# Ordering of the Vector engine's gain multiplies against the Scalar engine's squares on shared PSUM banks, with a shifted schedule for the first expert normalisation

A Trainium2 kernel in raw Bass, reviewed for correctness before it was run.

## The reference

~~~python
import jax, jax.numpy as jnp
from jax import lax
import numpy as np
import math
D_MODEL = 1024
BATCH = 1
SEQ = 256
DEPTH = 1
CONV_W = D_MODEL
CONV_K = 3
M_HEADS = 8
M_V = D_MODEL
M_DV = M_V // M_HEADS
M_DK = M_DV // 2
M_QK = M_HEADS * M_DK
QK_CONV_K = 4
CHUNK = 64
P_HEADS = 8
N_KEYS = 128
N_EXPERTS = N_KEYS * N_KEYS
P_TOPK = 16
P_DQ = 256
P_DKH = P_DQ // 2
P_BLOCK = 128
EPS = 1e-6
_IN_SIZES = (CONV_W, CONV_W, CONV_W, M_QK, M_QK, M_V, M_V, M_HEADS, M_HEADS, D_MODEL, D_MODEL)
IN_WIDTH = sum(_IN_SIZES)
SPLIT_IDX = tuple(int(s) for s in np.cumsum(_IN_SIZES)[:-1])
def rms_norm(x, w):
    xf = x.astype(jnp.float32)
    y = xf * lax.rsqrt(jnp.mean(xf * xf, axis=-1, keepdims=True) + EPS)
    return (y * w.astype(jnp.float32)).astype(x.dtype)
def modulate(h, shift, scale):
    return h * (1 + scale[:, None, :]) + shift[:, None, :]
def causal_dwconv(u, w):
    K = w.shape[0]
    S = u.shape[1]
    up = jnp.pad(u, ((0, 0), (K - 1, 0), (0, 0)))
    return sum(up[:, j:j + S] * w[j] for j in range(K))
def mlstm_chunkwise(q, k, v, i_pre, f_pre):
    B, H, S, DK = q.shape
    DV = v.shape[-1]
    NC = S // CHUNK
    q = q * (DK ** -0.5)
    logf = jax.nn.log_sigmoid(f_pre)
    def chunks(t):
        return jnp.moveaxis(t.reshape(B, H, NC, CHUNK, *t.shape[3:]), 2, 0)
    xs = (chunks(q), chunks(k), chunks(v), chunks(i_pre), chunks(logf))
    mask = jnp.tril(jnp.ones((CHUNK, CHUNK), dtype=bool))
    def step(carry, inp):
        C, n, m = carry
        qb, kb, vb, ib, lfb = inp
        b = jnp.cumsum(lfb, axis=-1)
        dlog = b[..., :, None] - b[..., None, :] + ib[..., None, :]
        dlog = jnp.where(mask, dlog, -jnp.inf)
        inter = b + m[..., None]
        m_t = jnp.maximum(inter, jnp.max(dlog, axis=-1))
        w_ts = jnp.exp(dlog - m_t[..., None])
        s_qk = jnp.einsum('bhtd,bhsd->bhts', qb, kb) * w_ts
        a_inter = jnp.exp(inter - m_t)
        num = jnp.einsum('bhts,bhsv->bhtv', s_qk, vb) + a_inter[..., None] * jnp.einsum('bhtd,bhdv->bhtv', qb, C)
        den = jnp.sum(s_qk, axis=-1) + a_inter * jnp.einsum('bhtd,bhd->bht', qb, n)
        h = num / jnp.maximum(jnp.abs(den), jnp.exp(-m_t))[..., None]
        b_last = b[..., -1]
        g = b_last[..., None] - b + ib
        m_new = jnp.maximum(b_last + m, jnp.max(g, axis=-1))
        decay = jnp.exp(b_last + m - m_new)
        ws = jnp.exp(g - m_new[..., None])
        C_new = decay[..., None, None] * C + jnp.einsum('bhs,bhsd,bhsv->bhdv', ws, kb, vb)
        n_new = decay[..., None] * n + jnp.einsum('bhs,bhsd->bhd', ws, kb)
        return (C_new, n_new, m_new), h
    init = (jnp.zeros((B, H, DK, DV), jnp.float32), jnp.zeros((B, H, DK), jnp.float32), jnp.zeros((B, H), jnp.float32))
    _, hs = lax.scan(step, init, xs)
    return jnp.moveaxis(hs, 0, 2).reshape(B, H, S, DV)
def token_mixer(h, w_in, conv_a_w, conv_qk_w, b_igate, b_fgate, mh_norm_w, w_branch_a, w_branch_m, w_out):
    B, S, _ = h.shape
    proj = h @ w_in
    c_gate, b_gate, x_in, q, k, v, o, i_pre, f_pre, ga, gm = jnp.split(proj, SPLIT_IDX, axis=-1)
    ya = b_gate * causal_dwconv(c_gate * x_in, conv_a_w)
    qk = jax.nn.silu(causal_dwconv(jnp.concatenate([q, k], axis=-1), conv_qk_w))
    q, k = jnp.split(qk, 2, axis=-1)
    def to_heads(t, d):
        return t.reshape(B, S, M_HEADS, d).transpose(0, 2, 1, 3).astype(jnp.float32)
    ig = (i_pre + b_igate).transpose(0, 2, 1).astype(jnp.float32)
    fg = (f_pre + b_fgate).transpose(0, 2, 1).astype(jnp.float32)
    hm = mlstm_chunkwise(to_heads(q, M_DK), to_heads(k, M_DK), to_heads(v, M_DV), ig, fg)
    hm = hm * lax.rsqrt(jnp.mean(hm * hm, axis=-1, keepdims=True) + EPS)
    hm = hm.transpose(0, 2, 1, 3).reshape(B, S, M_V) * mh_norm_w.astype(jnp.float32)
    ym = jax.nn.sigmoid(o) * hm.astype(h.dtype)
    mix = jax.nn.sigmoid(ga) * (ya @ w_branch_a) + jax.nn.sigmoid(gm) * (ym @ w_branch_m)
    return mix @ w_out
def peer(h, wq, subkeys, u, v):
    B, S, D = h.shape
    T = B * S
    ht = h.reshape(T, D)
    q = (ht @ wq).reshape(T, P_HEADS, 2, P_DKH)
    s = jnp.einsum('thcd,hcnd->thcn', q, subkeys).astype(jnp.float32)
    s1, i1 = lax.top_k(s[:, :, 0], P_TOPK)
    s2, i2 = lax.top_k(s[:, :, 1], P_TOPK)
    cand = (s1[..., :, None] + s2[..., None, :]).reshape(T, P_HEADS, P_TOPK * P_TOPK)
    sc, ci = lax.top_k(cand, P_TOPK)
    e = jnp.take_along_axis(i1, ci // P_TOPK, axis=-1) * N_KEYS + jnp.take_along_axis(i2, ci % P_TOPK, axis=-1)
    g = jax.nn.softmax(sc, axis=-1)
    nb = T // P_BLOCK
    def block(args):
        hb, eb, gb = args
        ub = jnp.take(u, eb, axis=0)
        z = jnp.einsum('thkd,td->thk', ub, hb)
        a = (jax.nn.gelu(z.astype(jnp.float32)) * gb).astype(hb.dtype)
        return jnp.einsum('thk,thkd->td', a, jnp.take(v, eb, axis=0))
    out = lax.map(block, (ht.reshape(nb, P_BLOCK, D), e.reshape(nb, P_BLOCK, P_HEADS, P_TOPK), g.reshape(nb, P_BLOCK, P_HEADS, P_TOPK)))
    return out.reshape(B, S, D).astype(h.dtype)
def first_inputs(seed: int = 0) -> dict:
    key = jax.random.key(seed)
    ks = jax.random.split(key, 24)
    L, D = DEPTH, D_MODEL
    def nrm(k, shape, scale):
        return jax.random.normal(k, shape, jnp.float32) * scale
    return {
        "x": nrm(ks[0], (BATCH, SEQ, D), 1.0),
        "c": nrm(ks[1], (BATCH, D), 1.0),
        "w_ada": nrm(ks[2], (L, D, 6 * D), 0.2 * D ** -0.5),
        "b_ada": nrm(ks[3], (L, 6 * D), 0.02),
        "norm1_pre": 1.0 + nrm(ks[4], (L, D), 0.05),
        "norm1_post": 1.0 + nrm(ks[5], (L, D), 0.05),
        "w_in": nrm(ks[6], (L, D, IN_WIDTH), D ** -0.5),
        "conv_a_w": nrm(ks[7], (L, CONV_K, CONV_W), CONV_K ** -0.5),
        "conv_qk_w": nrm(ks[8], (L, QK_CONV_K, 2 * M_QK), QK_CONV_K ** -0.5),
        "b_igate": nrm(ks[9], (L, M_HEADS), 0.1),
        "b_fgate": jnp.linspace(3.0, 6.0, M_HEADS, dtype=jnp.float32)[None, :] + nrm(ks[10], (L, M_HEADS), 0.1),
        "mh_norm_w": 1.0 + nrm(ks[11], (L, M_V), 0.05),
        "w_branch_a": nrm(ks[12], (L, CONV_W, D), CONV_W ** -0.5),
        "w_branch_m": nrm(ks[13], (L, M_V, D), M_V ** -0.5),
        "w_out": nrm(ks[14], (L, D, D), D ** -0.5),
        "norm2_pre": 1.0 + nrm(ks[15], (L, D), 0.05),
        "norm2_post": 1.0 + nrm(ks[16], (L, D), 0.05),
        "peer_wq": nrm(ks[17], (L, D, P_HEADS * P_DQ), D ** -0.5),
        "peer_subkeys": nrm(ks[18], (L, P_HEADS, 2, N_KEYS, P_DKH), P_DKH ** -0.5),
        "peer_u": nrm(ks[19], (L, N_EXPERTS, D), D ** -0.5),
        "peer_v": nrm(ks[20], (L, N_EXPERTS, D), D ** -0.5),
    }
def first_block(x, c, w_ada, b_ada, norm1_pre, norm1_post, w_in, conv_a_w, conv_qk_w, b_igate, b_fgate, mh_norm_w, w_branch_a, w_branch_m, w_out, norm2_pre, norm2_post, peer_wq, peer_subkeys, peer_u, peer_v):
    for l in range(DEPTH):
        ada = jax.nn.silu(c) @ w_ada[l] + b_ada[l]
        sh1, sc1, g1, sh2, sc2, g2 = jnp.split(ada, 6, axis=-1)
        h = modulate(rms_norm(x, norm1_pre[l]), sh1, sc1)
        y = token_mixer(h, w_in[l], conv_a_w[l], conv_qk_w[l], b_igate[l], b_fgate[l], mh_norm_w[l], w_branch_a[l], w_branch_m[l], w_out[l])
        x = x + g1[:, None, :] * rms_norm(y, norm1_post[l])
        h = modulate(rms_norm(x, norm2_pre[l]), sh2, sc2)
        y = peer(h, peer_wq[l], peer_subkeys[l], peer_u[l], peer_v[l])
        x = x + g2[:, None, :] * rms_norm(y, norm2_post[l])
    return x
HEAD_DIM = 64
N_ATTN_HEADS = 8
ATTN_WIDTH = N_ATTN_HEADS * HEAD_DIM
LRU_WIDTH = D_MODEL - ATTN_WIDTH
N_LRU_BLOCKS = 8
LRU_BLOCK = LRU_WIDTH // N_LRU_BLOCKS
MIX_WIDTH = ATTN_WIDTH + LRU_WIDTH
IN_WIDTH_2 = 3 * ATTN_WIDTH + 2 * LRU_WIDTH
CONV_WIDTH = 4
LRU_C = 8.0
D_FF = 4 * D_MODEL
BLOCK_Q = 128
def rms_norm_2(x, g):
    xf = x.astype(jnp.float32)
    y = xf * lax.rsqrt(jnp.mean(xf * xf, axis=-1, keepdims=True) + EPS)
    return (y * g.astype(jnp.float32)).astype(x.dtype)
def causal_depthwise_conv(u, w, b):
    S = u.shape[1]
    up = jnp.pad(u, ((0, 0), (CONV_WIDTH - 1, 0), (0, 0)))
    out = b
    for k in range(CONV_WIDTH):
        out = out + up[:, k:k + S] * w[k]
    return out
def _linear_rec_combine(left, right):
    a1, b1 = left
    a2, b2 = right
    return a1 * a2, a2 * b1 + b2
def rg_lru(u, w_rg, b_rg, w_ig, b_ig, lam):
    B, S, _ = u.shape
    ub = u.reshape(B, S, N_LRU_BLOCKS, LRU_BLOCK)
    r = jax.nn.sigmoid(jnp.einsum('bsnc,ncd->bsnd', ub, w_rg) + b_rg.reshape(N_LRU_BLOCKS, LRU_BLOCK))
    i = jax.nn.sigmoid(jnp.einsum('bsnc,ncd->bsnd', ub, w_ig) + b_ig.reshape(N_LRU_BLOCKS, LRU_BLOCK))
    r = r.reshape(B, S, LRU_WIDTH).astype(jnp.float32)
    i = i.reshape(B, S, LRU_WIDTH).astype(jnp.float32)
    log_a = -LRU_C * r * jax.nn.softplus(-lam.astype(jnp.float32))
    a = jnp.exp(log_a)
    mult = jnp.sqrt(-jnp.expm1(2.0 * log_a))
    bterm = mult * (i * u.astype(jnp.float32))
    _, h = lax.associative_scan(_linear_rec_combine, (a, bterm), axis=1)
    return h.astype(u.dtype)
def stick_breaking_attention(q, k, v):
    S = q.shape[1]
    scale = 1.0 / math.sqrt(HEAD_DIM)
    qf = q.astype(jnp.float32)
    kf = k.astype(jnp.float32)
    vf = v.astype(jnp.float32)
    outs = []
    for blk in range(S // BLOCK_Q):
        q0 = blk * BLOCK_Q
        end = q0 + BLOCK_Q
        z = jnp.einsum('bqhd,bkhd->bhqk', qf[:, q0:end], kf[:, :end]) * scale
        qpos = q0 + jnp.arange(BLOCK_Q)[:, None]
        kpos = jnp.arange(end)[None, :]
        mask = kpos < qpos
        log_one_minus = jnp.where(mask, jax.nn.log_sigmoid(-z), 0.0)
        suffix = lax.cumsum(log_one_minus, axis=3, reverse=True) - log_one_minus
        log_w = jax.nn.log_sigmoid(z) + suffix
        w = jnp.where(mask, jnp.exp(log_w), 0.0)
        outs.append(jnp.einsum('bhqk,bkhd->bqhd', w, vf[:, :end]))
    return jnp.concatenate(outs, axis=1).astype(v.dtype)
def hybrid_mixer(h, w_in, conv_w, conv_b, w_rg, b_rg, w_ig, b_ig, lam, q_norm_g, k_norm_g, w_out):
    B, S, _ = h.shape
    proj = h @ w_in
    q, k, v, xl, gl = jnp.split(proj, [ATTN_WIDTH, 2 * ATTN_WIDTH, 3 * ATTN_WIDTH, 3 * ATTN_WIDTH + LRU_WIDTH], axis=-1)
    q = rms_norm_2(q.reshape(B, S, N_ATTN_HEADS, HEAD_DIM), q_norm_g)
    k = rms_norm_2(k.reshape(B, S, N_ATTN_HEADS, HEAD_DIM), k_norm_g)
    v = v.reshape(B, S, N_ATTN_HEADS, HEAD_DIM)
    attn = stick_breaking_attention(q, k, v).reshape(B, S, ATTN_WIDTH)
    xl = causal_depthwise_conv(xl, conv_w, conv_b)
    lru = rg_lru(xl, w_rg, b_rg, w_ig, b_ig, lam) * jax.nn.gelu(gl)
    return jnp.concatenate([attn, lru], axis=-1) @ w_out
def sq_relu_mlp(h, w_up, w_down):
    return jnp.square(jax.nn.relu(h @ w_up)) @ w_down
def second_inputs(seed: int = 0) -> dict:
    key = jax.random.key(seed)
    ks = jax.random.split(key, 17)
    f32 = jnp.float32
    nrm = lambda kk, shape, s: jax.random.normal(kk, shape, f32) * s
    a0 = jax.random.uniform(ks[10], (DEPTH, LRU_WIDTH), f32, minval=0.9, maxval=0.999)
    return {
        'x': jax.random.normal(ks[0], (BATCH, SEQ, D_MODEL), f32),
        'norm1_g': 1.0 + nrm(ks[1], (DEPTH, D_MODEL), 0.02),
        'w_in': nrm(ks[2], (DEPTH, D_MODEL, IN_WIDTH_2), D_MODEL ** -0.5),
        'conv_w': nrm(ks[3], (DEPTH, CONV_WIDTH, LRU_WIDTH), CONV_WIDTH ** -0.5),
        'conv_b': nrm(ks[4], (DEPTH, LRU_WIDTH), 0.01),
        'w_rg': nrm(ks[5], (DEPTH, N_LRU_BLOCKS, LRU_BLOCK, LRU_BLOCK), LRU_BLOCK ** -0.5),
        'b_rg': nrm(ks[6], (DEPTH, LRU_WIDTH), 0.01),
        'w_ig': nrm(ks[7], (DEPTH, N_LRU_BLOCKS, LRU_BLOCK, LRU_BLOCK), LRU_BLOCK ** -0.5),
        'b_ig': nrm(ks[8], (DEPTH, LRU_WIDTH), 0.01),
        'lru_lambda': jnp.log(a0) - jnp.log1p(-a0),
        'q_norm_g': 1.0 + nrm(ks[11], (DEPTH, HEAD_DIM), 0.02),
        'k_norm_g': 1.0 + nrm(ks[12], (DEPTH, HEAD_DIM), 0.02),
        'w_out': nrm(ks[13], (DEPTH, MIX_WIDTH, D_MODEL), MIX_WIDTH ** -0.5),
        'norm2_g': 1.0 + nrm(ks[14], (DEPTH, D_MODEL), 0.02),
        'w_up': nrm(ks[15], (DEPTH, D_MODEL, D_FF), D_MODEL ** -0.5),
        'w_down': nrm(ks[16], (DEPTH, D_FF, D_MODEL), D_FF ** -0.5),
    }
def second_block(x, norm1_g, w_in, conv_w, conv_b, w_rg, b_rg, w_ig, b_ig, lru_lambda, q_norm_g, k_norm_g, w_out, norm2_g, w_up, w_down):
    for l in range(DEPTH):
        h = rms_norm_2(x, norm1_g[l])
        x = x + hybrid_mixer(h, w_in[l], conv_w[l], conv_b[l], w_rg[l], b_rg[l], w_ig[l], b_ig[l],
                             lru_lambda[l], q_norm_g[l], k_norm_g[l], w_out[l])
        h = rms_norm_2(x, norm2_g[l])
        x = x + sq_relu_mlp(h, w_up[l], w_down[l])
    return x
def setup_inputs(seed=0):
    out = dict(first_inputs(seed))
    for name, value in second_inputs(seed + 1).items():
        if name != "x":
            out[name + "_2"] = value
    return out
def reference(
    x, c, w_ada, b_ada, norm1_pre, norm1_post, w_in, conv_a_w, conv_qk_w, b_igate, b_fgate,
    mh_norm_w, w_branch_a, w_branch_m, w_out, norm2_pre, norm2_post, peer_wq, peer_subkeys,
    peer_u, peer_v, norm1_g_2, w_in_2, conv_w_2, conv_b_2, w_rg_2, b_rg_2, w_ig_2, b_ig_2,
    lru_lambda_2, q_norm_g_2, k_norm_g_2, w_out_2, norm2_g_2, w_up_2, w_down_2,
):
    x = first_block(
        x, c, w_ada, b_ada, norm1_pre, norm1_post, w_in, conv_a_w, conv_qk_w, b_igate, b_fgate,
        mh_norm_w, w_branch_a, w_branch_m, w_out, norm2_pre, norm2_post, peer_wq, peer_subkeys,
        peer_u, peer_v,
    )
    return second_block(
        x, norm1_g_2, w_in_2, conv_w_2, conv_b_2, w_rg_2, b_rg_2, w_ig_2, b_ig_2, lru_lambda_2,
        q_norm_g_2, k_norm_g_2, w_out_2, norm2_g_2, w_up_2, w_down_2,
    )
_drawn_inputs = setup_inputs
def setup_inputs(seed=0):
    import zlib
    import numpy as np
    out = dict(_drawn_inputs(seed))
    spreads = {}
    factors = {'norm1_pre': 2.814,
     'norm1_post': 3.609,
     'b_igate': 64.0,
     'mh_norm_w': 6.229,
     'norm2_post': 8.0,
     'norm1_g_2': 4.39,
     'conv_b_2': 6.39,
     'b_rg_2': 37.788,
     'b_ig_2': 31.492,
     'q_norm_g_2': 8.0,
     'k_norm_g_2': 8.0,
     'norm2_g_2': 9.342}
    for name, (base, spread) in spreads.items():
        noise = np.random.default_rng([zlib.crc32(name.encode()), seed]).standard_normal(out[name].shape)
        drawn = base * np.exp(spread * noise) if base else spread * noise
        out[name] = __import__('jax').numpy.asarray(drawn.astype(out[name].dtype))
    for name, factor in factors.items():
        out[name] = (out[name] * factor).astype(out[name].dtype)
    return out
~~~

## The kernel before

This version failed with a data race:

~~~text
PsumBankConflict: PSUM bank conflict (core 0): Activation READ(bank0) and the earlier DVE READ(bank0) both use PSUM bank 0, partitions 0-31, and nothing orders them: the earlier instruction is DVE instruction #399 and engine Activation is only synchronized with DVE instructions through #393. Two engines may not access one 2048-byte PSUM bank within the same 32-partition quadrant at the same time, reads included and whether or not their bytes overlap (here partitions 0-127 on DVE and 0-127 on Activation): the bank is one single-ported RAM per partition and the hardware does not arbitrate. On trn2 the NEFF runs to completion and NRT reports TRAINIUM_NC_ERROR_TYPE_PSUM_COLLISION (NRT_EXEC_COMPLETED_WITH_ERR, code 1004), a colliding read can return corrupted data and a colliding Activation or DVE write is mostly dropped; measured for every pairing of a PE write, an Activation read or write and a DVE read or write in one block, clean across quadrants and across banks. Order the two with a semaphore wait, or put them on different banks. (neuron-cc's scheduler fences such pairs, in a pass concourse does not run; Tile serializes the accesses to each PSUM bank.)
Prior Instruction I-9538 : DVE TensorTensor wait:S[s_first_half]>=1 out=[dt.float32@cg_set+512:[[2048, 128], [1, 512]]] in=[dt.float32@bank0_set:[[512, 128], [1, 512]], dt.float32@bc0_set+512:[[1024, 128], [1, 512]]] op=AluOpType.mult  update:S[s_y1n]++1
[cut]
~~~

Parts that the change does not touch are left out, as marked.

~~~python
import numpy as np
import concourse.bass as bass
from concourse import mybir
from contextlib import ExitStack
f32 = mybir.dt.float32
bf16 = mybir.dt.bfloat16
f32r = mybir.dt.float32r
u32 = mybir.dt.uint32
ALU = mybir.AluOpType
AF = mybir.ActivationFunctionType
AX = mybir.AxisListType
EPS = 1e-6
NEG = -1.0e30
LOWEST = -3.4e38
T, D = 256, 1024
NS = 5
NB = 3
NG = 11
NGB = 8
H2 = [slice(0, 512), slice(512, 1024)]
class Own:
    def __init__(self, order):
# ... lines 23 to 33 left out
ADA_AT = [("v0", 1), ("v0", 3), ("v1", 1), ("v1", 3), ("b", 2), ("b", 5), ("ga", 1), ("ga", 3), ("ga", 5), ("ga", 7),
          ("o", 2), ("o", 5), ("gm", 1), ("gm", 3), ("gm", 5), ("gm", 7)]
def plan_loads():
# ... lines 37 to 62 left out
    for nm, key, c0 in rest:
        plan(nm, key, 0, c0, 8, "cols")
    plan_t("wo0", "w_out", 0)
    plan_t("wo1", "w_out", 512)
    plan(("sk", 0), "peer_subkeys", 0, 0, 16)
    plan_f("wq", "peer_wq", 0, 2048)
# ... lines 69 to 89 left out
LOADS, CHUNKS = plan_loads()
# ... lines 91 to 99 left out
def build_program(nc, A, out):
    ctx = ExitStack()
    def sem(name):
        return ctx.enter_context(nc.semaphore(name))
    def sb(name, shape, dt=f32):
        return ctx.enter_context(nc.sbuf_tensor(name, shape, dt))
# ... lines 106 to 108 left out
    for n, (name, i, c, kind) in enumerate(chunks):
        chunk_at[(name[0], 2 * name[1] + c)] = n
    WQ0 = chunk_at["wq", 0]
    NCH = len(chunks)
    s_ring = [sem(f"s_ring{i}") for i in range(NS)]
    s_gath = [sem(f"s_gather{i}") for i in range(NG)]
    s_bc = [sem(f"s_bc{i}") for i in range(4)]
    s_x, s_p0, s_p1, s_gbias, s_if, s_bd, s_nb, s_n2, s_out = [sem("s_" + n) for n in (
        "x", "params0", "params1", "gate_bias", "w_if", "block_diag", "norm_bcast", "norms2", "out")]
    s_chunk, s_tr, s_ada0, s_adaR, s_gate, s_mlb, s_mlqk, s_mlo, s_score, s_comb, s_lgt, s_cum, s_val, s_lrug, s_first = [
        sem("s_" + n) for n in ("chunk", "transposed", "ada0_mm", "ada_mm", "gates_mm", "ml_bcast", "ml_qk", "ml_out",
                                "score_mm", "combine", "logits", "cums", "values", "lru_gates", "first_half")]
    (s_act, s_hi, s_fhi, s_nsq, s_nsd, s_cs, s_h, s_pad, s_silu, s_gx, s_v, s_mlw, s_hm, s_c, s_sig, s_sgm, s_sk, s_q,
     s_sct, s_ex, s_gelu, s_dg, s_lamx, s_v2, s_xl, s_rgt, s_w1, s_a2s, s_glg, s_relu) = [sem("s_" + n) for n in (
        "act", "hi", "feat_hi", "norm_sq", "norm_sd", "cs", "h_act", "pad", "silu", "gate_x", "v", "ml_w", "hm", "c",
        "sig", "sig_gm", "skeys", "q", "sct", "ex", "gelu", "dg", "lam_x", "v2", "xl", "lru_act", "w1", "a2_sqrt",
        "gl_gelu", "relu")]
    (s_vec, s_lov, s_flv, s_pc, s_acc, s_var, s_nrm, s_S1, s_hv, s_conv, s_gpre, s_gr, s_cols, s_mlW, s_mlS, s_den,
     s_accR, s_adab, s_u, s_ya, s_m1, s_mix, s_x1, s_y1, s_ei, s_dot, s_wgt, s_lamv, s_lam, s_qkt, s_xlc, s_qk2,
     s_idb, s_clip, s_spl, s_la, s_a2, s_lin, s_gl, s_lrum, s_gsq, s_xo, s_nmax, s_nbr, s_h2s, s_hu, s_rd) = [sem("s_" + n) for n in (
        "vec", "lo_vec", "feat_lo", "params", "ada0_acc", "var", "normed", "S1", "h_vec", "conv", "gate_pre",
        "gate_rows", "gate_cols", "ml_W", "ml_S", "den", "ada_acc", "ada_bc", "u", "ya", "m1", "mix", "x1", "y1n",
        "ei", "dot", "wgt", "lam_v", "lam", "qk_t", "xl_conv", "qkT2", "ident_b", "logit_clip", "softplus", "log_a",
        "a2", "lru_in", "gl", "lru_mul", "g_sq", "xo", "neg_max", "norm_bcast_read", "h2_done", "h_gained", "rstd_diag")]
    s_pool, s_flp, s_id, s_const, s_wbd, s_iu = [sem("s_" + n) for n in (
        "pool", "mix_lo", "ident", "consts", "wbd0", "iu")]
    def counted(*steps):
        at = {}
        for name, n in steps:
            for i in range(n):
                at[name, i] = len(at) + 1
        return at
    TR = counted(("p0", 1), ("x", 4), ("gates", 1), ("p1", 1), ("hm", 8), ("sk", 4), ("h2", 4), ("h3", 4), ("qk2", 4),
                 ("h4", 4))
    FHI = counted(("h", 4), ("wif", 1), ("ya", 8), ("ym", 8), ("mix", 8), ("h2", 4), ("h3", 4), ("val_a", 4),
                  ("lru", 2), ("val_b", 4), ("h4", 4), ("g", 32))
    FLV = counted(("h", 4), ("h2", 4), ("h3", 4), ("val", 8), ("h4", 4))
    FLP = counted(("wif", 1), ("ya", 8), ("ym", 8), ("mix", 8), ("lru", 2), ("g", 32))
    NORM = counted(("x", 2), ("hm", 1), ("y1", 2), ("h2", 2), ("y2a", 1), ("h3a", 1), ("y2b", 1), ("h3b", 1), ("q2", 2),
                   ("k2", 2), ("h4", 2))
    SQ = counted(("x", 2), ("y1", 4), ("h2", 4), ("y2a", 2), ("h3a", 2), ("y2b", 2), ("h3b", 2), ("q2", 2), ("k2", 2),
                 ("h4", 4))
    NORM |= {(m, a): NORM[m + "ab"[a], 0] for m in ("y2", "h3") for a in range(2)}
    SQ |= {(m, 2 * a + j): SQ[m + "ab"[a], j] for m in ("y2", "h3") for a in range(2) for j in range(2)}
    for table in (TR, FHI, FLV):
        table |= {("h4", 2 * a + g): table["h4", 0] + 2 * g + a for g in (1, 0) for a in (1, 0)}
    FIRST = counted(("wo1", 1), ("q", 2), ("y2", 1), ("wp", 1))
    W1 = counted(("exp", 1), ("ln", 1), ("w", 4), ("exp1", 1), ("ln1", 1), ("w1", 4))
    W1 |= {("exp", 1): W1["exp1", 0], ("ln", 1): W1["ln1", 0]} | {("w", 4 + h): W1["w1", h] for h in range(4)}
    VAL_BANK = [2, 3, 2, 3, 4, 5, 6, 7]
    ROUTE_AT = [2 if 4 <= i < 16 else int(i >= 16 and i % 16 < 12 and i // 16 + 2 < 16) for i in range(256)]
    EXP_AFTER = {1: 1, 3: 2} | {4 * n + 1: n + 2 for n in range(1, 14)}
    def landed(i):
        return s_gath[i % NG], 16 * (i // NG + 1)
    Q_DONE = {(0, 0): 2, (0, 1): 4} | {(h, a): 2 * h + 4 for h in range(1, 8) for a in range(2)}
    SC_DONE = {(0, 0): 2, (0, 1): 3} | {(h, a): h + 3 for h in range(1, 8) for a in range(2)}
    NORM_AT = (244, 245, 248, 249, 252)
    I_WQ, I_Q2 = load_at["wq", 0], load_at["q2", 0]
    A0, A1 = I_WQ % NS, (I_WQ + 1) % NS
    UV_SLOTS = [(I_WQ + 2 + j) % NS for j in range(3)]
    SLOT = [i % NS if i < I_WQ else (A0, A1)[(i - I_WQ) % 2] if i < I_Q2 else (I_WQ + i - I_Q2) % NS
            for i in range(len(loads))]
    BEFORE = [max((j for j in range(i) if SLOT[j] == SLOT[i]), default=None) for i in range(len(loads))]
    def arrived(i):
        return s_ring[SLOT[i]], 16 * SLOT[:i + 1].count(SLOT[i])
    ring = [sb(f"ring{i}", [128, 2048]) for i in range(NS)]
    whi = [sb(f"whi{i}", [128, 1024], f32r) for i in range(NB)]
    wlo = [sb(f"wlo{i}", [128, 1024], f32r) for i in range(NB)]
    xs = sb("xs", [128, 2, D])
    bc0 = sb("bc0", [128, D])
    bcs = sb("bcs", [128, 3, D])
    ident = sb("ident", [128, 128])
    masks = sb("masks", [128, 384])
    rows0 = sb("rows0", [128, 128])
    rows1 = sb("rows1", [128, 128])
    pc0 = sb("pc0", [128, 120])
    pc1 = sb("pc1", [128, 82])
    ada = sb("ada", [128, 16])
    cs = sb("cs", [128, 8])
    sm = sb("sm", [128, 160])
    gb = sb("gb", [8, 2])
    tri = sb("tri", [128, 2, 128])
    warm = sb("warm", [128, 2])
    iota16 = sb("iota16", [128, 16])
    mneg = sb("mneg", [128, 128], bf16)
    identb = sb("identb", [128, 128], bf16)
    banks = [ctx.enter_context(nc.psum_tensor(f"bank{i}", [128, 512], f32)) for i in range(8)]
    stage = ExitStack()
    def st(name, shape, dt=f32):
        return stage.enter_context(nc.sbuf_tensor(name, shape, dt))
    hh = st("hh", [128, 8, T], f32r)
    hl = st("hl", [128, 8, T], f32r)
    yh = st("yh", [128, 8, T], f32r)
    yl = st("yl", [128, 8, T], f32r)
    pad = st("pad", [128, 8, 260])
    cg = st("cg", [128, 8, T])
    qkT = st("qkT", [128, 8, T])
    vx = st("vx", [128, 2, 8, 129])
    ya = st("ya", [128, 8, T])
    xn = st("xn", [128, 2, D])
    gates = st("gates", [8, 4, T])
    ones8 = st("ones8", [8, T])
    scr = st("scr", [128, 1664])
    accd = st("accd", [128, 2, 1024])
    nb = st("nb", [128, D])
    sgt = st("sgt", [128, 2, T])
    wif = st("wif", [128, 8, 16])
    sel = st("sel", [8, 8, 128])
    ones_f = st("ones_f", [128, 128])
    stage.close()
    feats = ExitStack()
    hfh = feats.enter_context(nc.sbuf_tensor("hfh", [128, 8, T], f32r))
    hfl = feats.enter_context(nc.sbuf_tensor("hfl", [128, 8, T], f32r))
# ... lines 222 to 233 left out
    xn3 = feats.enter_context(nc.sbuf_tensor("xn3", [128, 2, D], f32))
# ... lines 235 to 285 left out
    G = [gates[:, i, :] for i in range(4)]
# ... lines 287 to 303 left out
    def ahead(n):
        return [n + 2] if 0 < n < WQ0 or WQ0 + 16 <= n < NCH - 2 else []
    ITS = [(n % 2, n // 2) for n in range(16)]
    def head_heads(pb):
        return pb[:, :].rearrange("p (h c) -> p h c", h=4)
    def tensor_program(e):
        o = Own(s_chunk)
        frees = [()] * 8
        def bank(b):
# ... lines 313 to 323 left out
        def product(name, f, b, xh, xl_, by_k=None):
# ... lines 325 to 332 left out
            for k in range(8):
                r = e.matmul(pb[:, 0:256], lo[:, k, :], xh[:, k, :], start=False, stop=k == 7)
            r.then_inc(*o.inc(s_chunk, n + 1))
        def part(name, j, c, two, xh, xl_, start, stop, by_k=None, first=None):
            n = chunk_at[name, 2 * j + c]
            hi, lo = split_done(n)
            for a in range(2):
# ... lines 340 to 347 left out
                if a == 0 and first:
                    r.then_inc(*o.inc(s_first, first))
            r.then_inc(*o.inc(s_chunk, n + 1))
        def token_product(name, b0, b1, xh, xl_, by_k=None, first=None):
            two = [bank(b0), bank(b1)]
# ... lines 353 to 424 left out
        def mlstm(i):
# ... lines 426 to 439 left out
            if 1 <= i <= 8:
                h = i - 1
                S = sbuf_[h % 2]
# ... lines 443 to 505 left out
        def mix_ready(k):
            e.wait_ge(s_fhi, FHI["mix", k])
            e.wait_ge(s_flp, FLP["mix", k])
        token_product("wo0", 4, 5, hh, hl, mix_ready)
        token_product("wo1", 0, 1, hh, hl, first=FIRST["wo1", 0])
        for i, b in enumerate((4, 5, 0, 1)):
            frees[b] = ((s_y1, i + 1), (s_nsq, SQ["y1", i]))
        n = load_at["sk", 0]
        e.wait_ge(*arrived(n))
# ... lines 515 to 565 left out
        for c in range(2):
            hi, lo = split_done(WQ0 + c)
            q = bank(c)[:, 0:256].rearrange("p (r t) -> p r t", r=2)
            for k in range(8):
# ... lines 570 to 575 left out
            for k in range(8):
                r = e.matmul(q, lo[:, k, :], twice(hfh[:, k, 0:128]), start=False, stop=k == 7)
            r.then_inc(*o.inc(s_first, FIRST["q", c]))
            frees[c] = ((s_q, 1 + c),)
        shifts((4, 5))
# ... lines 581 to 601 left out
        for n, (a, h) in enumerate(ITS):
            for k in range(16):
                i = 16 * n + k
                e.wait_ge(s_dg, i + 1)
                for j in range(2):
                    r = e.matmul(acc[a][j][:, :], dg[:, i % 4, :], expert_rows(i)[:, 1024 + 512 * j:1536 + 512 * j],
                                 start=h == 0 and k == 0, stop=h == 7 and k == 15)
                    if i == 255 and j == 0:
                        r.then_inc(*o.inc(s_first, FIRST["y2", 0]))
                r.then_inc(*o.inc(s_comb, i + 1))
                if k == 3 and n < 12:
                    query(4 + n)
# ... lines 614 to 617 left out
        for a in range(2):
            for j in range(2):
                frees[4 + 2 * a + j] = ((s_y1, 5 + 2 * a + j), (s_nsq, SQ["y2", 2 * a + j]))
        two = [bank(0), bank(1)]
        cs_ = []
        def q2_half(a, i0, i1):
# ... lines 624 to 627 left out
            for i in range(i0, i1):
# ... lines 629 to 634 left out
                if a:
                    r.then_inc(*o.inc(s_chunk, chunk_at["q2", i] + 1))
        for i in range(3):
            cs_.append(split_done(chunk_at["q2", i]))
# ... lines 639 to 709 left out
        def wp_parts(j, start, stop):
            for c in range(2):
                for half in range(2):
                    part(f"wp{c}", j, half, wp[c], mxh, mxl, start and half == 0, stop and half == 1, mx_ready,
                         FIRST["wp", 0] if c and stop and half else None)
        def mx_ready(k):
            if k >= 4:
# ... lines 717 to 748 left out
        for g in range(32):
# ... lines 750 to 752 left out
            for a in range(2):
                l_h, l_l = gh[:, g, 128 * a:128 * a + 128], gl_[:, g, 128 * a:128 * a + 128]
                for c in range(2):
# ... lines 756 to 760 left out
                    if g == 31:
                        r.then_inc(*o.inc(s_comb, 257 + 2 * a + c))
            if g < 31:
                r.then_inc(*o.inc(s_chunk, chunk_at["dn", g] + 1))
    def scalar_program(e):
        o = Own(s_act)
        def hi(n):
            i, v, h, _ = chunk_of(n)
            e.wait_ge(*arrived(i))
            if n >= NB:
                e.wait_ge(s_chunk, n - NB + 1)
            e.activation(h, v, AF.Copy).then_inc(*o.inc(s_hi, n + 1))
        def taken(name, f):
            n = chunk_at[name, f]
            for m in ahead(n):
                hi(m)
            e.wait_ge(s_chunk, n + 1)
        def load_sqrt():
            e.wait_ge(s_id, 1)
# ... lines 780 to 788 left out
        def square(junk, src, total, mark, i):
            e.activation(junk, src, AF.Square, accum_out=total).then_inc(*o.inc(s_nsq, SQ[mark, i]))
        def features_hi(a, g, pb, mark):
            e.wait_ge(s_tr, TR[mark, 2 * a + g])
# ... lines 793 to 797 left out
        for a in range(2):
            e.activation(xn[:, a, :], xs[:, a, :], AF.Square, accum_out=sm[:, a:a + 1]).then_inc(
                *o.inc(s_nsq, SQ["x", a]))
            sqrt(sm[:, 2 + a:3 + a], "x", a)
        for n in range(3):
# ... lines 803 to 892 left out
        for i in range(4):
            taken("wo0", i)
        e.wait_ge(s_sgm, 8)
        e.wait_ge(s_mix, 8)
        for a in range(2):
            square(h2t[:, a, H2[0]], banks[4 + a][:, :], ys[a][0], "y1", a)
        for i in range(4):
            for m in ahead(chunk_at["wo1", i]):
                hi(m)
        def output_square(a):
            square(h2t[:, a, H2[1]], banks[a][:, :], ys[a][1], "y1", 2 + a)
            root(ys[a], "y1", a)
        def tokens_square(a):
            for j in range(2):
# ... lines 907 to 909 left out
        def first_query(a, c):
            s_ = slice(128 * a, 128 * a + 128)
            e.wait_ge(s_chunk, WQ0 + c + 1) if a else e.wait_ge(s_first, FIRST["q", c])
            e.activation(qT[:, c, s_], banks[c][:, s_], AF.Copy).then_inc(*o.inc(s_q, 2 * a + c + 1))
        def route_exp(n):
            p = rx[:, n % 3, :]
            e.wait_ge(s_nmax, n + 1)
            e.activation(p[:, 16:32], p[:, 0:16], AF.Exp, bias=p[:, 32:33], accum_out=p[:, 33:34]).then_inc(
                *o.inc(s_ex, n + 1))
        e.wait_ge(s_first, FIRST["wo1", 0])
        output_square(0)
        e.wait_ge(s_chunk, WQ0)
        output_square(1)
        for g in range(4):
# ... lines 924 to 926 left out
        tokens_square(0)
        hi(WQ0 + 2)
        for g in range(2):
            features_hi(0, g, banks[(6, 7)[g]], "h2")
# ... lines 931 to 944 left out
        first_query(1, 0)
        hi(WQ0 + 3)
        first_query(1, 1)
        e.wait_ge(s_score, SC_DONE[0, 1])
# ... lines 949 to 956 left out
        def query(g):
            e.wait_ge(s_chunk, WQ0 + g + 1)
            e.wait_ge(s_score, SC_DONE[g // 2 - 1, 1])
            e.activation(qT[:, g % 2, :], banks[g % 3][:, 0:256], AF.Copy).then_inc(*o.inc(s_q, g + 3))
# ... lines 961 to 967 left out
        def diagonal(i):
            if i % 4 == 0 or i > 252:
                e.wait_ge(s_wgt, i // 4 + 1 if i < 252 else i - 252 + 64)
            if i >= 4:
                e.wait_ge(s_comb, i - 3)
            e.activation(dg[:, i % 4, :], ident[:, :], AF.Copy,
                         scale=za[:, i // 16 % 2, 16 + i % 16:17 + i % 16]).then_inc(*o.inc(s_dg, i + 1))
# ... lines 975 to 981 left out
        def experts_square(a):
            e.wait_ge(s_ei, 16)
            for j in range(2):
                e.wait_ge(s_comb, 240) if a == 0 else e.wait_ge(s_first, FIRST["y2", 0]) if j == 0 else e.wait_ge(s_comb, 256)
                square(junks[j], banks[4 + 2 * a + j][:, :], ys[a][j], "y2", 2 * a + j)
            root(ys[a], "y2", a)
        def block_square(a):
            for j in range(2):
# ... lines 990 to 995 left out
        for n in range(16):
            if n < 15:
                hi(WQ0 + 4 + n)
            for q in range(4):
                g = 4 * n + q
# ... lines 1001 to 1030 left out
        for m in range(3):
            hi(WQ0 + 19 + m)
        for wi, nm in enumerate(("q2", "k2")):
            if wi:
                for i in range(4):
                    taken("k2", i)
            e.wait_ge(s_chunk, chunk_at[nm, 3] + 1)
            for a in range(2):
                if wi:
                    e.wait_ge(s_qkt, a + 1)
                e.activation(sqb[:, 512 * a:512 * a + 512], banks[2 * wi + a][:, :], AF.Square).then_inc(
                    *o.inc(s_nsq, SQ[nm, a]))
                sqrt(s8[:, 16 * wi + 8 * a:16 * wi + 8 * a + 8], nm, a)
        for i in range(4):
# ... lines 1045 to 1121 left out
    def vector_program(e):
# ... lines 1123 to 1127 left out
        def taken(name, f):
            n = chunk_at[name, f]
            for m in ahead(n):
                lo(m)
            e.wait_ge(s_chunk, n + 1)
        def var(r, ssq, count, *mark):
            e.tensor_scalar(r, ssq, 1.0 / count, EPS, ALU.mult, ALU.add).then_inc(*o.inc(s_var, NORM[mark]))
# ... lines 1135 to 1137 left out
        def root_bias(sums, mark, a, first):
            e.wait_ge(s_nsq, first)
            e.tensor_scalar(sums[3], sums[0], 1.0 / 1024, EPS, ALU.mult, ALU.add).then_inc(*o.inc(s_var, NORM[mark, a]))
        def rstd(sums, mark, a):
# ... lines 1142 to 1208 left out
        for p, js in enumerate(((0, 1), (3, 4), (6, 7))):
            if p == 2:
                for a in range(2):
                    e.wait_ge(s_nsq, SQ["x", a])
                    var(sm[:, 2 + a:3 + a], sm[:, a:a + 1], 1024.0, "x", a)
                    e.tensor_scalar(xn[:, a, :], xs[:, a, :], sm[:, 2 + a:3 + a], None, ALU.mult).then_inc(
# ... lines 1215 to 1339 left out
        e.wait_ge(s_hm, 8)
        var(rsm, ssm, 128.0, "hm", 0)
        for a in range(2):
            e.tensor_tensor(hm[:, 8 * a:8 * a + 8, :], hm[:, 8 * a:8 * a + 8, :],
                            rsm[:, 8 * a:8 * a + 8].unsqueeze(2).to_broadcast([128, 8, 128]), ALU.mult).then_inc(
                *o.inc(s_den, 9 + a))
        for j in range(4):
            for i in range(2):
                for m in ahead(chunk_at["ga", 2 * j + i]):
                    lo(m)
            ada_step("ga", 2 * j + 1)
            for i in range(2):
                f = 2 * j + i
                taken("wa", f)
                e.wait_ge(s_sig, f + 1)
                e.tensor_tensor(m1[:, f, :], banks[2 + i][:, 0:256], sgt[:, i, :], ALU.mult).then_inc(*o.inc(s_m1, f + 1))
            if j == 2:
                ada_sum(1)
        e.wait_ge(s_pc, 2)
        e.wait_ge(s_flp, FLP["ya", 7])
        for h in range(8):
            for m in ahead(chunk_at["o", h]):
                lo(m)
            e.wait_ge(s_tr, TR["hm", h])
            e.wait_ge(s_sig, 9 + h)
            e.scalar_tensor_tensor(out=ya[:, h, :], in0=banks[4 + h % 2][:, 0:256], scalar=mh_w[:, h:h + 1],
                                   in1=sgt[:, h % 2, :], op0=ALU.mult, op1=ALU.mult).then_inc(*o.inc(s_ya, 9 + h))
            if h:
                lows("ym", h - 1, yh, yl, ya)
            ada_step("o", h)
        lows("ym", 7, yh, yl, ya)
        for f in range(8):
            for m in ahead(chunk_at["gm", f]):
                lo(m)
            ada_step("gm", f)
            if f == 0:
                ada_sum(2)
        for f in range(8):
            taken("wm", f)
            e.wait_ge(s_sgm, f + 1)
            e.tensor_tensor(mix[:, f, :], banks[f % 4][:, 0:256], cg[:, f, :], ALU.mult).then_inc(*o.inc())
            e.wait_ge(*o.now)
            e.tensor_tensor(mix[:, f, :], mix[:, f, :], m1[:, f, :], ALU.add).then_inc(*o.inc(s_mix, f + 1))
            if f:
                lows("mix", f - 1, hh, hl, mix)
            if f == 2:
                ada_sum(3)
        lows("mix", 7, hh, hl, mix)
        for i in range(4):
            for m in ahead(chunk_at["wo0", i]):
                lo(m)
        for i in range(4):
            for m in ahead(chunk_at["wo1", i]):
                lo(m)
            if i < 2:
                e.wait_ge(s_chunk, chunk_at["wo0", 3] + 1)
                e.wait_ge(*o.now)
                gained(jks[i][:, H2[0]], banks[4 + i][:, :], bc[0][:, H2[0]], s_y1)
        for a in range(2):
            root_bias(ys[a], "y1", a, SQ["y1", a])
        def output_norm(a):
            e.wait_ge(s_chunk, WQ0) if a else e.wait_ge(s_first, FIRST["wo1", 0])
            gained(jks[a][:, H2[1]], banks[a][:, :], bc[0][:, H2[1]], s_y1)
            rstd(ys[a], "y1", a)
            for j in range(2):
                add_normed(a, j, jks[a][:, H2[j]])
        def tokens_norm(a):
            e.wait_ge(*o.now)
            gained(h2t[:, a, H2[0]], xs[:, a, H2[0]], bcs[:, 0, H2[0]], s_hu)
            root_bias(hs[a], "h2", a, SQ["h2", 2 * a])
            gained(h2t[:, a, H2[1]], xs[:, a, H2[1]], bcs[:, 0, H2[1]], s_hu)
            rstd(hs[a], "h2", a)
            diagonal(a)
        def tokens_done(a):
            for j in range(2):
                e.wait_ge(s_tr, TR["h2", 2 * a + j])
                e.scalar_tensor_tensor(out=h2t[:, a, H2[j]], in0=h2t[:, a, H2[j]], scalar=hs[a][2], in1=bcs[:, 1, H2[j]],
                                       op0=ALU.mult, op1=ALU.add).then_inc(*o.inc(s_h2s))
        output_norm(0)
        tokens_norm(0)
        for g in range(2):
            features_lo(0, g, banks[(6, 7)[g]], "h2")
        output_norm(1)
        lo(WQ0 + 2)
        tokens_norm(1)
        def route(n):
            a, h = ITS[n]
            p, iu = pk[:, :], pku[:, :]
            s2nd, cand, cm2 = p[:, 0:256], p[:, 256:512], p[:, 768:1024]
            o3 = p[:, 512:768].rearrange("p (k a) -> p k a", a=16)
            v1, scv, nmax = p[:, 1024:1056], rx[:, n % 3, 0:16], rx[:, n % 3, 32:33]
            e12, ix = p[:, 1056:1088], iu[:, 48:64]
            if n >= 3:
                e.wait_ge(s_wgt, 4 * n - 8)
            e.wait_ge(s_sct, SC_DONE[h, a] if n else 1)
            e.wait_ge(*o.now)
            for c in range(2):
                if c and n == 0:
                    e.wait_ge(s_sct, 2)
                s = sct[:, h % 2, 2 * a + c, :]
                va, vb = v1[:, 16 * c:16 * c + 8], v1[:, 16 * c + 8:16 * c + 16]
                m2 = s2nd[:, 128 * c:128 * c + 128]
                e.max(va, s).then_inc(*o.inc())
                e.wait_ge(*o.now)
                e.max_index(iu[:, 16 * c:16 * c + 8], va, s).then_inc(*o.inc())
                e.match_replace(m2, va, s, LOWEST).then_inc(*o.inc())
                t = o.now
                yield
                e.wait_ge(*t)
                e.max(vb, m2).then_inc(*o.inc())
                e.wait_ge(*o.now)
                e.max_index(iu[:, 16 * c + 8:16 * c + 16], vb, m2).then_inc(*o.inc())
                t = o.now
                yield
            e.wait_ge(*t)
            e.tensor_tensor(cand.rearrange("p (a b) -> p a b", a=16), v1[:, 0:16].unsqueeze(2).to_broadcast([128, 16, 16]),
                            v1[:, 16:32].unsqueeze(1).to_broadcast([128, 16, 16]), ALU.add).then_inc(*o.inc())
# ... lines 1457 to 1460 left out
            e.wait_ge(*t)
            e.max_index(iu[:, 32:40], scv[:, 0:8], cand).then_inc(*o.inc())
            e.match_replace(cm2, scv[:, 0:8], cand, LOWEST).then_inc(*o.inc())
            t = o.now
            yield
            e.wait_ge(*t)
            e.max(scv[:, 8:16], cm2).then_inc(*o.inc())
            e.wait_ge(*o.now)
            e.max_index(iu[:, 40:48], scv[:, 8:16], cm2).then_inc(*o.inc())
            t = o.now
            yield
            e.wait_ge(*t)
            e.tensor_scalar(nmax, scv[:, 0:1], -1.0, None, ALU.mult).then_inc(*o.inc(s_nmax, n + 1))
            for c in range(2):
                e.tensor_scalar(ix, iu[:, 32:48], (4, 15)[c], None,
                                (ALU.logical_shift_right, ALU.bitwise_and)[c]).then_inc(*o.inc())
                e.wait_ge(*o.now)
                e.tensor_tensor(o3, ix.unsqueeze(2).to_broadcast([128, 16, 16]),
                                iota16[:, :].unsqueeze(1).to_broadcast([128, 16, 16]), ALU.is_equal).then_inc(*o.inc())
                t = o.now
                yield
                e.wait_ge(*t)
                e.tensor_tensor(o3, o3, iu[:, 16 * c:16 * c + 16].unsqueeze(1).to_broadcast([128, 16, 16]),
                                ALU.mult).then_inc(*o.inc())
                e.wait_ge(*o.now)
                e.tensor_reduce(e12[:, 16 * c:16 * c + 16], o3, AX.X, ALU.add).then_inc(*o.inc())
                t = o.now
                yield
                e.wait_ge(*t)
            e.scalar_tensor_tensor(out=ei[:, a, 16 * h:16 * h + 16], in0=e12[:, 0:16], scalar=128.0, in1=e12[:, 16:32],
                                   op0=ALU.mult, op1=ALU.add).then_inc(*o.inc(s_ei, n + 1))
        def dot(i):
            n, row = i // 16, expert_rows(i)[:, 0:1024]
            if i % 16 == 0 and n >= 2:
                e.wait_ge(s_wgt, 4 * n - 4)
            e.wait_ge(*landed(i))
            e.tensor_tensor_reduce(row, row, h2t[:, ITS[n][0], :], 1.0, 0.0, ALU.mult, ALU.add,
                                   za[:, n % 2, i % 16:i % 16 + 1]).then_inc(*o.inc(s_dot, i + 1))
        def weight(g):
            n, c = g // 4, 4 * (g % 4)
            p, av = rx[:, n % 3, :], za[:, n % 2, 16 + c:20 + c]
            if c == 0:
                e.wait_ge(s_ex, n + 1)
                e.reciprocal(p[:, 33:34], p[:, 33:34]).then_inc(*o.inc())
                e.wait_ge(*o.now)
            e.wait_ge(s_gelu, g + 1)
            e.scalar_tensor_tensor(out=av, in0=av, scalar=p[:, 33:34], in1=p[:, 16 + c:20 + c], op0=ALU.mult,
                                   op1=ALU.mult).then_inc(*o.inc(s_wgt, g + 1))
        def last_weight(c):
            av = za[:, 1, 28 + c:29 + c]
            e.wait_ge(s_gelu, 63 + c + 1)
            e.scalar_tensor_tensor(out=av, in0=av, scalar=rx[:, 0, 33:34], in1=rx[:, 0, 28 + c:29 + c], op0=ALU.mult,
                                   op1=ALU.mult).then_inc(*o.inc(s_wgt, 63 + c + 1))
        def experts_norm(a):
            for j in range(2):
                e.wait_ge(s_comb, 240) if a == 0 else e.wait_ge(s_first, FIRST["y2", 0]) if j == 0 else e.wait_ge(s_comb, 256)
                e.wait_ge(*o.now)
                gained(h2t[:, a, H2[j]], banks[4 + 2 * a + j][:, :], bcs[:, 2, H2[j]], s_y1)
                if a and j == 0:
                    root_bias(ys[a], "y2", a, SQ["y2", 2 * a])
            z = o.now
            yield
            if a == 0:
                root_bias(ys[a], "y2", a, SQ["y2", 2 * a])
            rstd(ys[a], "y2", a)
            e.wait_ge(*z)
            for j in range(2):
                add_normed(a, j, h2t[:, a, H2[j]])
            x = o.now
            yield
            e.wait_ge(s_n2, 32)
            e.wait_ge(*x)
            gained(h2t[:, a, H2[0]], xs[:, a, H2[0]], bcs[:, 0, H2[0]], s_hu)
            if a:
                root_bias(hs[a], "h3", a, SQ["h3", 2 * a])
            gained(h2t[:, a, H2[1]], xs[:, a, H2[1]], bcs[:, 0, H2[1]], s_hu)
            yield
            if a == 0:
                root_bias(hs[a], "h3", a, SQ["h3", 2 * a])
            rstd(hs[a], "h3", a)
            diagonal(a)
            yield
            for g in range(2):
                features_lo(a, g, banks[2 * a + g], "h3")
        def lru_rate():
            l0, l1, l2, _, l4 = lam_s
            e.wait_ge(s_lamx, 3)
            e.tensor_scalar(l2, l1, 1.0, None, ALU.add).then_inc(*o.inc(s_lamv, 1))
            e.wait_ge(s_lamv, 1)
            e.tensor_scalar(l4, l2, -1.0, None, ALU.add).then_inc(*o.inc())
            e.wait_ge(*o.now)
            e.tensor_tensor(l4, l1, l4, ALU.subtract).then_inc(*o.inc())
            e.wait_ge(*o.now)
            e.reciprocal(l2, l2).then_inc(*o.inc())
            e.wait_ge(*o.now)
            e.tensor_tensor(l4, l4, l2, ALU.mult).then_inc(*o.inc())
            e.tensor_scalar(l0, lam, -1.0, 0.0, ALU.mult, ALU.max).then_inc(*o.inc())
            e.wait_ge(*o.now)
            e.tensor_tensor(l3, l3, l4, ALU.add).then_inc(*o.inc())
            e.wait_ge(*o.now)
            e.tensor_tensor(l3, l3, l0, ALU.add).then_inc(*o.inc())
            e.wait_ge(*o.now)
            e.tensor_scalar(l3, l3, -8.0, None, ALU.mult).then_inc(*o.inc(s_lam, 1))
        for _ in route(0):
            pass
        for g in range(2):
            features_lo(1, g, banks[(4, 5)[g]], "h2")
        for a in range(2):
            tokens_done(a)
        norm0 = experts_norm(0)
        rt, n_rt = route(1), 1
        for i in range(256):
# ... lines 1573 to 1577 left out
            if i == 1:
                lo(WQ0 + 3)
            if i % 16 == 4 and i < 240:
                lo(WQ0 + 4 + i // 16)
            if i >= 252:
                last_weight(i - 252)
            elif i % 4 == 3:
                weight(i // 4)
            if i == 233:
                lru_rate()
            if i in NORM_AT:
                next(norm0, None)
        for _ in experts_norm(1):
            pass
        for m in range(3):
            lo(WQ0 + 19 + m)
        for wi, nm in enumerate(("q2", "k2")):
            if wi:
                for i in range(4):
                    lo(chunk_at["k2", i] + 2)
            for a in range(2):
                sl = s8[:, 16 * wi + 8 * a:16 * wi + 8 * a + 8]
                e.wait_ge(s_nsq, SQ[nm, a])
                e.tensor_reduce(sl, sqb[:, 512 * a:512 * a + 512].rearrange("p (h c) -> p h c", h=8), AX.X,
                                ALU.add).then_inc(*o.inc())
# ... lines 1603 to 1687 left out
        for j in range(2):
            for a in range(2):
                last = chunk_at[f"wp{j}", 1] + 1
                e.wait_ge(s_first, FIRST["wp", 0]) if j and a == 0 else e.wait_ge(s_chunk, last)
                e.tensor_tensor(xs[:, a, H2[j]], xs[:, a, H2[j]], banks[2 * j + a][:, :], ALU.add).then_inc(
                    *o.inc(s_gsq, 2 * j + a + 1))
            e.wait_ge(*o.now)
            for a in range(2):
                gained(xn3[:, a, H2[j]], xs[:, a, H2[j]], bcs[:, 1, H2[j]], s_hu)
                if j == 0:
                    root_bias(hs[a], "h4", a, SQ["h4", a])
        for a in range(2):
            rstd(hs[a], "h4", a)
# ... lines 1701 to 1718 left out
        for a in range(2):
            for c in range(2):
                xo = xs[:, a, 512 * c:512 * c + 512]
                e.wait_ge(s_comb, 257 + 2 * a + c)
                e.tensor_tensor(xo, xo, banks[4 + 2 * a + c][:, :], ALU.add).then_inc(*o.inc(s_xo, 2 * a + c + 1))
    def gpsimd_program(e):
# ... lines 1725 to 1764 left out
        for i in range(256):
            n = i // 16
            e.wait_ge(s_ei, n + 1)
            if i >= NG:
                e.wait_ge(s_comb, i - NG + 1)
            a, h = ITS[n]
            at = 16 * h + i % 16
            e.indirect_dma_start(
                out=expert_rows(i), out_offset=None, in_=A["peer_uv"],
                in_offset=bass.IndirectOffsetOnAxis(ap=ei[:, a, at:at + 1], axis=0)).then_inc(s_gath[i % NG], 16)
        e.wait_ge(s_comb, 256)
        e.wait_ge(s_flv, FLV["h3", 3])
        e.wait_ge(s_fhi, FHI["h3", 3])
# ... lines 1778 to 1784 left out
    def sync_program(e):
# ... lines 1786 to 1803 left out
        for i in range(4, len(loads)):
# ... lines 1805 to 1810 left out
            if I_Q2 + 2 <= i < I_Q2 + 5:
                last = max(r for r in range(256) if r % NG == NGB + UV_SLOTS.index(SLOT[i]))
                e.wait_ge(s_comb, last + 1)
            e.dma_start(ring[SLOT[i]][:, :], A["weights"][i]).then_inc(s_ring[SLOT[i]], 16)
        for a in range(2):
# ... lines 1816 to 1827 left out
_INS = ["x", "c", "b_ada", "norm1_pre", "norm1_post", "conv_a_w", "conv_qk_w", "b_igate", "b_fgate", "mh_norm_w",
        "norm2_pre", "norm2_post", "norm1_g_2", "conv_w_2", "conv_b_2", "w_rg_2", "b_rg_2", "w_ig_2",
        "b_ig_2", "lru_lambda_2", "q_norm_g_2", "k_norm_g_2", "norm2_g_2"]
def kernel(**inputs):
# ... lines 1832 to 1836 left out
    for name, a in given.items():
        arrays[f"in_{name}"] = a
        aps[name] = nc.dram_tensor(f"in_{name}", a.shape, mybir.dt.from_np(a.dtype), kind="ExternalInput").ap()
    out = nc.dram_tensor("out_x", (1, 256, 1024), mybir.dt.float32, kind="ExternalOutput").ap()
# ... lines 1841 to 1844 left out
~~~

## The change

The post-norms of the mixer output and of the PEER output read each PSUM result twice: ScalarE squares it for the row sum, and VectorE multiplies it by the gain row. The change makes VectorE wait for the `s_nsq` count of the square on that same bank, instead of waiting for the matmul alone, so the two reads never overlap. The first two steps of the interleaved norm for token half 0 move from expert indices 244 and 245 to 245 and 246, which leaves ScalarE time to finish its squares.

~~~diff
--- before.py
+++ after.py
@@ -161,9 +161,9 @@
     def landed(i):
         return s_gath[i % NG], 16 * (i // NG + 1)
     Q_DONE = {(0, 0): 2, (0, 1): 4} | {(h, a): 2 * h + 4 for h in range(1, 8) for a in range(2)}
     SC_DONE = {(0, 0): 2, (0, 1): 3} | {(h, a): h + 3 for h in range(1, 8) for a in range(2)}
-    NORM_AT = (244, 245, 248, 249, 252)
+    NORM_AT = (245, 246, 248, 249, 252)
     I_WQ, I_Q2 = load_at["wq", 0], load_at["q2", 0]
     A0, A1 = I_WQ % NS, (I_WQ + 1) % NS
     UV_SLOTS = [(I_WQ + 2 + j) % NS for j in range(3)]
     SLOT = [i % NS if i < I_WQ else (A0, A1)[(i - I_WQ) % 2] if i < I_Q2 else (I_WQ + i - I_Q2) % NS
@@ -1391,15 +1391,15 @@
         for i in range(4):
             for m in ahead(chunk_at["wo1", i]):
                 lo(m)
             if i < 2:
-                e.wait_ge(s_chunk, chunk_at["wo0", 3] + 1)
+                e.wait_ge(s_nsq, SQ["y1", i])
                 e.wait_ge(*o.now)
                 gained(jks[i][:, H2[0]], banks[4 + i][:, :], bc[0][:, H2[0]], s_y1)
         for a in range(2):
             root_bias(ys[a], "y1", a, SQ["y1", a])
         def output_norm(a):
-            e.wait_ge(s_chunk, WQ0) if a else e.wait_ge(s_first, FIRST["wo1", 0])
+            e.wait_ge(s_nsq, SQ["y1", 2 + a])
             gained(jks[a][:, H2[1]], banks[a][:, :], bc[0][:, H2[1]], s_y1)
             rstd(ys[a], "y1", a)
             for j in range(2):
                 add_normed(a, j, jks[a][:, H2[j]])
@@ -1512,9 +1512,9 @@
             e.scalar_tensor_tensor(out=av, in0=av, scalar=rx[:, 0, 33:34], in1=rx[:, 0, 28 + c:29 + c], op0=ALU.mult,
                                    op1=ALU.mult).then_inc(*o.inc(s_wgt, 63 + c + 1))
         def experts_norm(a):
             for j in range(2):
-                e.wait_ge(s_comb, 240) if a == 0 else e.wait_ge(s_first, FIRST["y2", 0]) if j == 0 else e.wait_ge(s_comb, 256)
+                e.wait_ge(s_nsq, SQ["y2", 2 * a + j])
                 e.wait_ge(*o.now)
                 gained(h2t[:, a, H2[j]], banks[4 + 2 * a + j][:, :], bcs[:, 2, H2[j]], s_y1)
                 if a and j == 0:
                     root_bias(ys[a], "y2", a, SQ["y2", 2 * a])
~~~

## The check

The check is the build for the chip, then a run in the instruction-level simulator with its race detector on. The run must end, and the outputs must be finite and agree with the reference within bounds. The ways it can end:

A. it passes
B. a data race: two accesses to the same memory (SBUF, PSUM or DRAM) that nothing orders, a PSUM bank conflict among them
C. a semaphore race: a wait that different increments can meet, or an increment or clear that is not ordered with a wait and can change what the wait sees
D. deadlock or hang: instructions wait on each other for ever, whether the build finds the cycle, the simulator stops, or the run times out
E. NaN or inf turns up in an output or on the way
F. wrong values: finite, but they differ from the reference by more than the check allows
G. a read of memory that was never written or still holds another tile's data, or an access out of bounds
H. the build refuses the kernel: no space, an operand or instruction that the hardware rules do not allow, or a check of the builder such as low-precision accumulation
I. the chip stops the program with an error

## The review, before the run

**Banks 4, 5, 0 and 1, mixer output ("y1").** `SQ` counts x as 1–2, y1 as 3–6, h2 as 7–10, y2a as 11–12, h3a as 13–14 and y2b as 15–16.
- ScalarE squares banks 4 and 5 as counts 3 and 4. VectorE now waits on `SQ["y1", i]`, which is 3 and 4, and reads `banks[4 + i]`.
- `output_square(a)` gives counts 5 and 6 on banks 0 and 1. `output_norm(a)` waits on `SQ["y1", 2 + a]`, which matches bank for bank.
- This orders the pair named in the report. The PSUM page counts read against read on one bank and quadrant as a collision, so an order was needed.

**Matmul before VectorE read.** The direct waits on `s_first` and `s_chunk` are gone from VectorE. ScalarE still waits on `s_first` or `s_chunk` (`WQ0`) before the square whose completion raises `s_nsq`, so the order carries through. The same holds for `s_comb` 240, `s_first` 4 and `s_comb` 256 in `experts_square`.

**Banks 4–7, expert output ("y2").** `SQ["y2", 2*a+j]` maps to 11, 12, 15 and 16, in the order in which ScalarE squares banks 4, 5, 6 and 7. While token half 1 accumulates into banks 6 and 7 (i from 240), only banks 4 and 5 are read. For i = 255, bank 6 is read after the j = 0 matmul while PE writes bank 7.

**Bank reuse.** `frees` asks for both `s_y1` and `s_nsq`. The `s_y1` order is unchanged: 1–2 for wo0, 3–4 for wo1, 5–8 for the experts.

**Deadlock, y1.**
- VectorE's new waits for 3 and 4 come inside the wo1 loop. ScalarE makes both squares before its wo1 `hi` calls, and they need only wo0's chunks, `s_sgm` and `s_mix`, all supplied earlier.
- `output_square(0)` is followed by `root`, which needs `root_bias`. VectorE issues `root_bias` for both halves before `output_norm(0)`.
- `output_norm(1)` waits for 6, but `tokens_norm(0)` has already waited for 7.

**Deadlock, y2 half 0.** This place deserves the least trust, because the ScalarE loop body that places `experts_square(0)` is cut.
- At i = 245 VectorE has issued its weights through `weight(60)` (i = 243) and waits for 11 and 12. ScalarE needs `s_comb` 240, hence `s_dg` 240 and `s_wgt` 60, which is `weight(59)` at i = 239.
- The old schedule already waited at 245 for `s_nsq` 11 in `root_bias`, and for the root in `rstd`. So `experts_square(0)` had to be reachable at that point, and the new schedule asks for nothing earlier.
- ScalarE then stops in `root` until `root_bias` at i = 246. Between 245 and 246 there is only a dot, whose gather needs `s_comb` 236. `weight(61)`, which needs a later gelu, is at 247, after the root is released.
- Five entries in `NORM_AT` still match four yields plus the tail.

**Deadlock, y2 half 1.** `root_bias` already waited for 15 right after the first multiply. Count 16 additionally needs only PE's `s_comb` 256.

**SBUF reuse.** `jks` and `h2t` outputs are written no earlier than before. `dot` for token half 0 ends at i = 239, so overwriting `h2t[:, 0]` at 245 is safe on the in-order engine with its `e.wait_ge(*o.now)`. ScalarE's junk writes into `h2t` are ordered by `rstd`.

**Semaphores.** `s_nsq` is raised only by ScalarE and `s_first` only by PE, in fixed order. The `s_first` increments that VectorE no longer waits for remain, so later counts such as `FIRST["wp", 0]` = 5 keep their value.

**Later code.** The earlier run stopped at its first conflict, so later bank sharing may not have been checked. In the visible parts, q2/k2 go through squares and roots before VectorE's normalisation. The wp sums have VectorE reading bank 2 while PE finishes bank 3. The final adds wait on `s_comb` 257–260. No second unordered pair is visible.

**Numerics, shapes.** Operands and arithmetic are identical; only waits and positions move.

Chances: A 0.80, B 0.08, C 0.01, D 0.05, E 0.01, F 0.03, G 0.01, H 0.01, I 0.00.

Forecast: A

## The result

The version failed with a data race.

~~~text
RaceCondition: Single-core race (core 0)
READ(h2t) without proper synchronization with prior op WRITE(h2t) which is DVE instruction #448, but this READ is only synchronized with DVE instructions through #445.
Prior Instruction I-9629 : DVE TensorScalarPtr wait:S[s_transposed]>=20 out=[dt.float32@h2t_set:[[2048, 128], [1, 512]]] in=[dt.float32@h2t_set:[[2048, 128], [1, 512]], dt.float32@sm_set+98:[[160, 128], [1, 1]], dt.float32@bcs_set+1024:[[3072, 128], [1, 512]]] op0=AluOpType.mult reverse0=False op1=AluOpType.add reverse1=False apply_transpose=False is_tensor_scalar_addr=False is_scalar_tensor_tensor=True is_tensor_tensor_scan=False negate_second_output=False  update:S[s_h2_done]++1
Current Instruction I-9637 : DVE TENSOR_TENSOR_REDUCE wait:S[s_gather0]>=16 out=[dt.float32@gbuf_set:[[16384, 128], [1, 1024]], dt.float32@za_set:[[64, 128], [1, 1]]] in=[dt.float32@gbuf_set:[[16384, 128], [1, 1024]], dt.float32@h2t_set:[[2048, 128], [1, 1024]], 0, 1] isa_opcode=174 verify=True op_name=TENSOR_TENSOR_REDUCE rd1_en=True subdim=0 shape=CustomDveShape.TTSS imm2=0.0 row=1 perf_max=0 stateful=False 
~~~

## The repair

A later version passed the same check. Against the failing version:

~~~diff
--- before.py
+++ after.py
@@ -1485,20 +1485,20 @@
                 e.wait_ge(*o.now)
                 e.tensor_reduce(e12[:, 16 * c:16 * c + 16], o3, AX.X, ALU.add).then_inc(*o.inc())
                 t = o.now
                 yield
                 e.wait_ge(*t)
             e.scalar_tensor_tensor(out=ei[:, a, 16 * h:16 * h + 16], in0=e12[:, 0:16], scalar=128.0, in1=e12[:, 16:32],
                                    op0=ALU.mult, op1=ALU.add).then_inc(*o.inc(s_ei, n + 1))
         def dot(i):
             n, row = i // 16, expert_rows(i)[:, 0:1024]
-            if i % 16 == 0 and n >= 2:
-                e.wait_ge(s_wgt, 4 * n - 4)
+            if i % 16 == 0:
+                e.wait_ge(s_wgt, 4 * n - 4) if n >= 2 else e.wait_ge(s_h2s, 2 * n + 2)
             e.wait_ge(*landed(i))
             e.tensor_tensor_reduce(row, row, h2t[:, ITS[n][0], :], 1.0, 0.0, ALU.mult, ALU.add,
                                    za[:, n % 2, i % 16:i % 16 + 1]).then_inc(*o.inc(s_dot, i + 1))
         def weight(g):
             n, c = g // 4, 4 * (g % 4)
             p, av = rx[:, n % 3, :], za[:, n % 2, 16 + c:20 + c]
             if c == 0:
                 e.wait_ge(s_ex, n + 1)
                 e.reciprocal(p[:, 33:34], p[:, 33:34]).then_inc(*o.inc())
~~~

## Why

**The fault.** The missing order is between two VectorE instructions in lines the change did not touch. `tokens_done(a)` writes `h2t[:, a, H2[j]]` and raises a semaphore: `op0=ALU.mult, op1=ALU.add).then_inc(*o.inc(s_h2s))`. `dot(i)` then reads `h2t[:, ITS[n][0], :]`. Its only visible waits are `if i % 16 == 0 and n >= 2:`, which skips groups 0 and 1, and `e.wait_ge(*landed(i))`.

**Which instructions the message names.**
- The writer waits for `S[s_transposed]>=20`. `TR` counts p0 as 1, x as 2–5, gates as 6, p1 as 7, hm as 8–15 and sk as 16–19, so `TR["h2", 0]` is 20. With `h2t_set` at offset 0 and `bcs_set+1024`, this is `tokens_done(0)`, j = 0.
- The reader waits for `S[s_gather0]>=16`. `landed(i)` returns that pair only for i = 0, so it is `dot(0)`, which reads all 1024 columns of half 0.

**Why the gather gives no order.** Gather 0 waits for `s_ei` at 1, which `route(0)` raises at its end. In code order VectorE runs `route(0)`, then `features_lo(1, g, ...)`, then `tokens_done`, then the expert loop. That gather's wait therefore cannot cover a `tokens_done` write.

**Why no routing step helps.** `ROUTE_AT[0]` works out to 0, and `route(1)` is a generator, so creating it executes none of its waits. The checker accordingly finds `dot(0)` synchronised with VectorE only through #445, while the write is #448.

**Why it appeared now.** The version before stopped at a PSUM conflict whose earlier instruction was VectorE #399, ahead of #448. The edited y1 waits come before `tokens_done` in code order, so neither the old nor the new ones could order a later read after its write. The edits to `experts_norm` and `NORM_AT` act at i = 244 and later. The same gap therefore stood in the older text, hidden behind the first report. That version carried past its first conflict was not run.

**The repair.** The new line waits `e.wait_ge(s_h2s, 2 * n + 2)` at i = 0 and i = 16.
- At n = 0 the value is 2, the count after both writes of half 0.
- At n = 1, `ITS[1]` is token half 1 and the value is 4, the count after both of its writes.
- All four increments come before `dot(0)` in code order, so neither wait can block for ever.

This cures the race, because the reader now waits on the writer's own completion. The rewritten condition keeps `e.wait_ge(s_wgt, 4 * n - 4)` for n >= 2, so that part has no bearing on the fault. The `s_nsq` waits and the new `NORM_AT` stay in the version that passed, so they did not cause this race.

**Not settled.** The evidence does not show which wait gave the order through #445. It also does not show whether the n = 1 wait is needed: `weight(0)` and the start of `route(1)` both wait on `o.now` before i = 16, but `Own` is cut. A repair with the n = 0 wait alone was not run.

## On a chip

Harm on a chip is possible in kind but not shown here: the Trainium skill's VectorE page measured stale data when a Vector instruction read what the one directly before it had written with no semaphore, and found that one intervening Vector instruction removed it. By the visible code the other three `tokens_done` writes follow #448 and two follow the second write of half 0, so this placement may well read good data by luck of timing, which is an inference from that measurement and not a guarantee.

## The review in hindsight

The forecast was A, with 0.08 on B. The review's conclusions about the change itself hold: the `SQ` counts, the deadlock checks and the numerics stand, since the repaired version keeps those lines and passes.

The step that fell short was the look at later code. Its opening was right: "The earlier run stopped at its first conflict, so later bank sharing may not have been checked." It saw that later faults could be hidden, then looked only at PSUM banks and concluded "No second unordered pair is visible." The SBUF paragraph treated `h2t` only as a buffer to be overwritten: "`dot` for token half 0 ends at i = 239". It never asked what orders the first `dot` after the writes in `tokens_done`.

The visible lines gave ground for doubt. `s_h2s` is raised four times and no visible line waits on it. `dot` guards only `n >= 2` and the gather. `landed(0)` goes back to `route(0)`, which precedes `tokens_done`, and `ROUTE_AT[0]` is 0. Lines 1573 to 1577 might have held a wait, so the reading could not have been certain, but B deserved much more weight.

## What to carry to other kernels

When a run stops at its first race, its race detector has not checked what would have run after that point, so review a fix for that race together with every later write and read, SBUF as well as PSUM. In-order issue on one engine does not count as order between a write and a later read: look for a wait that covers the write, directly or through others, or an explicit drain. A semaphore that is raised with no wait in sight, and a guard that skips the first trips of a loop, are good places to start. A wait on a DMA says nothing of another engine's write unless the issuing engine had waited, directly or through others, for that write.
